# Moving the gate-chunk loads from the sync queue to the GpSimd queue, and retuning the step schedule around the gate build

A Trainium2 kernel in raw Bass, reviewed for correctness before it was run.

## The reference

~~~python
import jax, jax.numpy as jnp
from jax import lax
import numpy as np
D_MODEL = 1024
BATCH = 1
SEQ = 128
DEPTH = 1
DEC_BATCH = 1
DEC_SEQ = 512
PAST_LEN = 128
GRID_W = 64
EPS = 1e-6
FOURIER_GROUPS = 8
FOURIER_GROUP_DIM = 128
FOURIER_DIM = FOURIER_GROUPS * FOURIER_GROUP_DIM
D_INNER = 2 * D_MODEL
HEAD_DIM = 64
N_HEADS = D_INNER // HEAD_DIM
N_GROUPS = 4
HEADS_PER_GROUP = N_HEADS // N_GROUPS
D_STATE = 128
GN = N_GROUPS * D_STATE
CONV_DIM = D_INNER + 2 * GN
CONV_W = 5
CHUNK = 128
COL_Z = FOURIER_DIM
COL_XBC = COL_Z + D_INNER
COL_DT = COL_XBC + CONV_DIM
COL_GATE = COL_DT + 2 * N_HEADS
D_IN_PROJ = COL_GATE + 2 * D_MODEL
PEER_HEADS = 8
N_KEYS = 128
N_EXPERTS = N_KEYS * N_KEYS
D_KEY = 256
HALF_KEY = D_KEY // 2
TOPK = 16
TOKEN_BLOCK = 128
kernel_name = 'hybrid_fnet_ssd_peer_diffusion_step'
def _rmsnorm(x, w):
    xf = x.astype(jnp.float32)
    y = xf * lax.rsqrt(jnp.mean(xf * xf, axis=-1, keepdims=True) + EPS)
    return (y * w.astype(jnp.float32)).astype(x.dtype)
def _grid_posemb(rows, dtype):
    r = jnp.repeat(jnp.arange(rows, dtype=jnp.float32), GRID_W)
    col = jnp.tile(jnp.arange(GRID_W, dtype=jnp.float32), rows)
    quarter = D_MODEL // 4
    omega = 1.0 / (10000.0 ** (jnp.arange(quarter, dtype=jnp.float32) / quarter))
    ar = r[:, None] * omega
    ac = col[:, None] * omega
    return jnp.concatenate([jnp.sin(ar), jnp.cos(ar), jnp.sin(ac), jnp.cos(ac)], axis=-1).astype(dtype)
def _fourier_mix(u):
    b, L, _ = u.shape
    ug = u.astype(jnp.float32).reshape(b, L, FOURIER_GROUPS, FOURIER_GROUP_DIM)
    f = jnp.fft.fft2(ug, axes=(1, 3), norm='ortho').real
    return f.reshape(b, L, FOURIER_DIM).astype(u.dtype)
def _centred_dwconv(u, w, bias):
    pad = CONV_W // 2
    L = u.shape[1]
    up = jnp.pad(u, ((0, 0), (pad, pad), (0, 0)))
    out = bias
    for k in range(CONV_W):
        out = out + up[:, k:k + L] * w[k]
    return out
def _ssd_scan(x, dt_raw, Bm, Cm, a_log, dt_bias, d_skip, h0):
    f32 = jnp.float32
    b, L = x.shape[:2]
    nc = L // CHUNK
    dt = jax.nn.softplus(dt_raw.astype(f32) + dt_bias.astype(f32))
    dA = dt * (-jnp.exp(a_log.astype(f32)))
    xf = x.astype(f32)
    xc = (xf * dt[..., None]).reshape(b, nc, CHUNK, N_GROUPS, HEADS_PER_GROUP, HEAD_DIM)
    dAc = dA.reshape(b, nc, CHUNK, N_GROUPS, HEADS_PER_GROUP)
    Bc = Bm.astype(f32).reshape(b, nc, CHUNK, N_GROUPS, D_STATE)
    Cc = Cm.astype(f32).reshape(b, nc, CHUNK, N_GROUPS, D_STATE)
    cs = jnp.cumsum(dAc, axis=2)
    lower = jnp.tril(jnp.ones((CHUNK, CHUNK), dtype=bool))[:, :, None, None]
    seg = cs[:, :, :, None] - cs[:, :, None, :]
    decay_in = jnp.exp(jnp.where(lower, seg, -jnp.inf))
    cb = jnp.einsum('bclgn,bcsgn->bclsg', Cc, Bc)
    y_diag = jnp.einsum('bclsg,bclsgr,bcsgrp->bclgrp', cb, decay_in, xc)
    decay_to_end = jnp.exp(cs[:, :, -1:] - cs)
    chunk_states = jnp.einsum('bctgn,bctgr,bctgrp->bcgrpn', Bc, decay_to_end, xc)
    chunk_decay = jnp.exp(cs[:, :, -1])
    def carry_state(h, inp):
        st, dec = inp
        return h * dec[..., None, None] + st, h
    h_init = h0.astype(f32).reshape(b, N_GROUPS, HEADS_PER_GROUP, HEAD_DIM, D_STATE)
    h_last, h_enter = lax.scan(carry_state, h_init,
                               (jnp.moveaxis(chunk_states, 1, 0), jnp.moveaxis(chunk_decay, 1, 0)))
    h_enter = jnp.moveaxis(h_enter, 0, 1)
    y_off = jnp.einsum('bctgn,bcgrpn,bctgr->bctgrp', Cc, h_enter, jnp.exp(cs))
    y = (y_diag + y_off).reshape(b, L, N_HEADS, HEAD_DIM) + d_skip.astype(f32)[:, None] * xf
    return y, h_last.reshape(b, N_HEADS, HEAD_DIM, D_STATE)
def _ssd_branch(u_z, u_xbc, u_dt, w_conv, b_conv, a_log, dt_bias, d_skip, w_norm, h0):
    b, L = u_xbc.shape[:2]
    xbc = jax.nn.silu(_centred_dwconv(u_xbc, w_conv, b_conv))
    x = xbc[..., :D_INNER].reshape(b, L, N_HEADS, HEAD_DIM)
    Bm = xbc[..., D_INNER:D_INNER + GN].reshape(b, L, N_GROUPS, D_STATE)
    Cm = xbc[..., D_INNER + GN:].reshape(b, L, N_GROUPS, D_STATE)
    rev = lambda t: jnp.flip(t, axis=1)
    y_f, h_f = _ssd_scan(x, u_dt[..., :N_HEADS], Bm, Cm, a_log[0], dt_bias[0], d_skip[0], h0[:, 0])
    y_b, h_b = _ssd_scan(rev(x), rev(u_dt[..., N_HEADS:]), rev(Bm), rev(Cm),
                         a_log[1], dt_bias[1], d_skip[1], h0[:, 1])
    y = (y_f + rev(y_b)).reshape(b, L, D_INNER)
    y = _rmsnorm(y * jax.nn.silu(u_z.astype(jnp.float32)), w_norm).astype(u_z.dtype)
    return y, jnp.stack([h_f, h_b], axis=1)
def _token_mixer(h, h0, w_in, w_conv, b_conv, a_log, dt_bias, d_skip, ssd_norm, w_fourier, w_ssd_out, w_out):
    b, L, _ = h.shape
    proj = h @ w_in
    a_out = _fourier_mix(proj[..., :FOURIER_DIM]) @ w_fourier
    s_y, h_fin = _ssd_branch(proj[..., COL_Z:COL_XBC], proj[..., COL_XBC:COL_DT], proj[..., COL_DT:COL_GATE],
                             w_conv, b_conv, a_log, dt_bias, d_skip, ssd_norm, h0)
    b_out = s_y @ w_ssd_out
    gates = jax.nn.sigmoid(proj[..., COL_GATE:].astype(jnp.float32)).reshape(b, L, 2, D_MODEL)
    merged = (gates[:, :, 0] * a_out.astype(jnp.float32) + gates[:, :, 1] * b_out.astype(jnp.float32)).astype(h.dtype)
    return merged @ w_out, h_fin
def _peer(h, w_query, sub_keys, expert_u, expert_v):
    shape = h.shape
    blocks = h.reshape(-1, TOKEN_BLOCK, D_MODEL)
    def block_fn(xb):
        t = xb.shape[0]
        q = (xb @ w_query).reshape(t, PEER_HEADS, 2, HALF_KEY)
        s = jnp.einsum('thik,hink->thin', q, sub_keys).astype(jnp.float32)
        v_half, i_half = lax.top_k(s, TOPK)
        cand = (v_half[:, :, 0, :, None] + v_half[:, :, 1, None, :]).reshape(t, PEER_HEADS, TOPK * TOPK)
        cand_idx = (i_half[:, :, 0, :, None] * N_KEYS + i_half[:, :, 1, None, :]).reshape(t, PEER_HEADS, TOPK * TOPK)
        top_v, top_pos = lax.top_k(cand, TOPK)
        idx = jnp.take_along_axis(cand_idx, top_pos, axis=-1)
        g = jax.nn.softmax(top_v, axis=-1)
        u = expert_u[idx]
        act = jax.nn.gelu(jnp.einsum('thkd,td->thk', u, xb).astype(jnp.float32))
        v = expert_v[idx]
        return jnp.einsum('thk,thkd->td', (g * act).astype(xb.dtype), v)
    return lax.map(block_fn, blocks).reshape(shape)
def _layer(x, cond, h0, lw):
    (w_ada, b_ada, n_mix_pre, n_mix_post, n_ffn_pre, n_ffn_post, w_in, w_conv, b_conv, a_log, dt_bias,
     d_skip, ssd_norm, w_fourier, w_ssd_out, w_out, peer_query, peer_sub_keys, peer_u, peer_v) = lw
    m = jax.nn.silu(cond.astype(jnp.float32)) @ w_ada.astype(jnp.float32) + b_ada.astype(jnp.float32)
    m = m.astype(x.dtype)[:, None, :]
    shift1, scale1, gate1, shift2, scale2, gate2 = jnp.split(m, 6, axis=-1)
    h = _rmsnorm(x, n_mix_pre) * (1 + scale1) + shift1
    mix, h_fin = _token_mixer(h, h0, w_in, w_conv, b_conv, a_log, dt_bias, d_skip, ssd_norm,
                              w_fourier, w_ssd_out, w_out)
    x = x + gate1 * _rmsnorm(mix, n_mix_post)
    h = _rmsnorm(x, n_ffn_pre) * (1 + scale2) + shift2
    x = x + gate2 * _rmsnorm(_peer(h, peer_query, peer_sub_keys, peer_u, peer_v), n_ffn_post)
    return x, h_fin
def setup_inputs(seed: int = 0) -> dict:
    key = jax.random.key(seed)
    ks = jax.random.split(key, 32)
    f32 = jnp.float32
    nrm = lambda k, shape, s: jax.random.normal(k, shape, f32) * s
    dt0 = jnp.exp(jax.random.uniform(ks[14], (DEPTH, 2, N_HEADS), f32, np.log(1e-3), np.log(1e-1)))
    return {
        'x_prompt': nrm(ks[0], (BATCH, SEQ, D_MODEL), 1.0),
        'x_sample': nrm(ks[1], (DEC_BATCH, DEC_SEQ, D_MODEL), 1.0),
        'state_ssd': nrm(ks[2], (DEC_BATCH, DEPTH, 2, N_HEADS, HEAD_DIM, D_STATE), 0.1),
        'c': nrm(ks[3], (DEC_BATCH, D_MODEL), 1.0),
        'c_ctx': nrm(ks[4], (D_MODEL,), 1.0),
        'w_ada': nrm(ks[5], (DEPTH, D_MODEL, 6 * D_MODEL), 0.3 * D_MODEL ** -0.5),
        'b_ada': nrm(ks[6], (DEPTH, 6 * D_MODEL), 0.02),
        'norm_mix_pre': 1.0 + nrm(ks[7], (DEPTH, D_MODEL), 0.02),
        'norm_mix_post': 1.0 + nrm(ks[8], (DEPTH, D_MODEL), 0.02),
        'norm_ffn_pre': 1.0 + nrm(ks[9], (DEPTH, D_MODEL), 0.02),
        'norm_ffn_post': 1.0 + nrm(ks[10], (DEPTH, D_MODEL), 0.02),
        'w_in': nrm(ks[11], (DEPTH, D_MODEL, D_IN_PROJ), D_MODEL ** -0.5),
        'w_conv': nrm(ks[12], (DEPTH, CONV_W, CONV_DIM), CONV_W ** -0.5),
        'b_conv': nrm(ks[13], (DEPTH, CONV_DIM), 0.02),
        'a_log': jnp.log(jax.random.uniform(ks[15], (DEPTH, 2, N_HEADS), f32, 1.0, 16.0)),
        'dt_bias': dt0 + jnp.log(-jnp.expm1(-dt0)),
        'd_skip': 1.0 + nrm(ks[16], (DEPTH, 2, N_HEADS), 0.1),
        'ssd_norm': 1.0 + nrm(ks[17], (DEPTH, D_INNER), 0.02),
        'w_fourier': nrm(ks[18], (DEPTH, FOURIER_DIM, D_MODEL), FOURIER_DIM ** -0.5),
        'w_ssd_out': nrm(ks[19], (DEPTH, D_INNER, D_MODEL), D_INNER ** -0.5),
        'w_out': nrm(ks[20], (DEPTH, D_MODEL, D_MODEL), D_MODEL ** -0.5),
        'peer_query': nrm(ks[21], (DEPTH, D_MODEL, PEER_HEADS * D_KEY), D_MODEL ** -0.5),
        'peer_sub_keys': nrm(ks[22], (DEPTH, PEER_HEADS, 2, N_KEYS, HALF_KEY), HALF_KEY ** -0.5),
        'peer_u': nrm(ks[23], (DEPTH, N_EXPERTS, D_MODEL), D_MODEL ** -0.5),
        'peer_v': nrm(ks[24], (DEPTH, N_EXPERTS, D_MODEL), D_MODEL ** -0.5),
    }
def reference(x_prompt, x_sample, state_ssd, c, c_ctx, w_ada, b_ada, norm_mix_pre, norm_mix_post,
              norm_ffn_pre, norm_ffn_post, w_in, w_conv, b_conv, a_log, dt_bias, d_skip, ssd_norm,
              w_fourier, w_ssd_out, w_out, peer_query, peer_sub_keys, peer_u, peer_v):
    rows = x_sample.shape[1] // GRID_W
    ctx = x_prompt
    lat = x_sample + _grid_posemb(rows, x_sample.dtype)[None]
    zero_state = jnp.zeros((x_prompt.shape[0], 2, N_HEADS, HEAD_DIM, D_STATE), jnp.float32)
    ctx_states = []
    for l in range(DEPTH):
        lw = (w_ada[l], b_ada[l], norm_mix_pre[l], norm_mix_post[l], norm_ffn_pre[l], norm_ffn_post[l],
              w_in[l], w_conv[l], b_conv[l], a_log[l], dt_bias[l], d_skip[l], ssd_norm[l],
              w_fourier[l], w_ssd_out[l], w_out[l], peer_query[l], peer_sub_keys[l], peer_u[l], peer_v[l])
        ctx, h_ctx = _layer(ctx, c_ctx[None, :], zero_state, lw)
        ctx_states.append(h_ctx.astype(x_prompt.dtype))
        lat, _ = _layer(lat, c, state_ssd[:, l], lw)
    y_prompt = ctx
    y_sample = lat
    new_state_ssd = jnp.stack(ctx_states, axis=1)
    return (y_prompt, y_sample, new_state_ssd)
_drawn_inputs = setup_inputs
def setup_inputs(seed=0):
    import zlib
    import numpy as np
    out = dict(_drawn_inputs(seed))
    spreads = {}
    factors = {'state_ssd': 3.555,
     'norm_mix_post': 4.766,
     'norm_ffn_post': 8.0,
     'd_skip': 2.868,
     'ssd_norm': 4.597}
    for name, (base, spread) in spreads.items():
        noise = np.random.default_rng([zlib.crc32(name.encode()), seed]).standard_normal(out[name].shape)
        drawn = base * np.exp(spread * noise) if base else spread * noise
        out[name] = __import__('jax').numpy.asarray(drawn.astype(out[name].dtype))
    for name, factor in factors.items():
        out[name] = (out[name] * factor).astype(out[name].dtype)
    return out
~~~

## The kernel before

This version passed the check below.

Parts that the change does not touch are left out, as marked.

~~~python
from contextlib import ExitStack, contextmanager
import numpy as np
import concourse.bass as bass
from concourse import mybir
from concourse.bass import ds
F32 = mybir.dt.float32
BF16 = mybir.dt.bfloat16
U32 = mybir.dt.uint32
I32 = mybir.dt.int32
ACT = mybir.ActivationFunctionType
ALU = mybir.AluOpType
AX = mybir.AxisListType
P = 128
D = 1024
KT = D // P
NT = 5
LAT = (NT - 1) * P
TOK = NT * P
HEADS, HD, NG = 32, 64, 4
HG = HEADS // NG
GC = HG * HD
DI = HEADS * HD
TAPS = 5
COL_Z, COL_X = 1024, 3072
COL_B, COL_C = COL_X + DI, COL_X + DI + NG * P
COL_DT = COL_X + DI + 2 * NG * P
COL_GATE = COL_DT + 2 * HEADS
D_IN = COL_GATE + 2 * D
PH, TOPK, NKEY = 8, 16, 128
EPS = 1e-6
GELU_C, GELU_A = float(np.sqrt(2 / np.pi)), 0.044715
NEG = -1e30
LOWEST = -3.0e38
NS = NT * PH
SH1, SC1, GA1, SH2, SC2, GA2 = range(6)
JOB_ADA, JOB_XBC, JOB_U, JOB_TAIL = 0, 12, 20, 22
CTX, LAT4 = (0,), (1, 2, 3, 4)
STAGES = ("GB0", "SO0", "SO1", "GB1", "SO2", "SO3", "WO0", "WO1")
TAIL = ([("c", n) for n in ("Z0", "Z1", "Z2", "Z3", "FO0", "FO1", "GA0", "GA1") + STAGES]
# ... lines 40 to 42 left out
TILES = {"c": CTX, "l": LAT4}
JOB = {job: JOB_TAIL + i for i, job in enumerate(TAIL)}
# ... lines 45 to 51 left out
Q = product_numbers()
# ... lines 53 to 61 left out
G = gate_numbers()
def g_end(who, name):
    return G[who, name] + len(TILES[who])
SQ_Y = {(0, j): j + 1 for j in range(4)}
SQ_Y.update({(t, j): 8 + 4 * j + t - 1 for j in range(4) for t in LAT4})
SQ_M = {(0, 0): 5, (0, 1): 6}
SQ_X = {0: 7}
WO_ORDER = (3, 4, 1, 2)
for n_, t_ in enumerate(WO_ORDER):
    SQ_M[t_, 0], SQ_M[t_, 1], SQ_X[t_] = 24 + 3 * n_, 25 + 3 * n_, 26 + 3 * n_
ROOT_Y = {"c": 1, "l": 4}
ROOT_M, ROOT_N = {0: 2}, {0: 3}
# ... lines 74 to 80 left out
XB_UNITS = 7
EVEN = LAT // 2 + 1
LEAD = 20
CSTEPS = PH * TOPK + LEAD
WITH = {"FO1": (1, 1, 1, 1), "GA0": (1, 1, 1, 1), "GA1": (1, 1, 1, 1), "Z0": (2, 2, 2, 2), "Z1": (2, 2, 2, 2),
        "Z2": (2, 2, 2, 2), "Z3": (2, 2, 2, 2), "GB0": (3, 3, 3, 3), "SO0": (2, 2, 2, 2), "SO1": (2, 2, 2, 2),
        "GB1": (3, 3, 3, 3), "SO2": (2, 2, 2, 2), "SO3": (2, 2, 2, 2), "WO0": (2, 2, 2, 2), "WO1": (2, 2, 2, 2)}
TOPS_AT = {2: 2, 8: 3, 14: 4, 20: 5, 26: 6, 32: 7}
# ... lines 89 to 98 left out
GATES, GATES_DONE, STEPS_DONE = gates_before()
PICKS = PH * TOPK
APART, WHOLE = (1, 2), (3, 4)
GATHERED = 3 * PICKS
APART_LEAD = 40
V_ROWS, U_ROWS, LATE_ROWS = (0, 1, 2, 3), (4, 5, 6, 7), (6, 7, 8, 9)
def row_slot(kind, k):
    j = k - PICKS
    if kind == "u":
        if j < 0:
            return U_ROWS[k % 4]
        return (U_ROWS + V_ROWS)[j % 8] if j < 32 else LATE_ROWS[j % 4]
    late = k - (GATHERED - APART_LEAD)
    return V_ROWS[k % 4] if late < 0 else (V_ROWS + LATE_ROWS)[late % 8]
ROW_ORDER = ([row for j in range(PICKS + LEAD) for row in [("u", j)] * (j < PICKS) + [("v", j - LEAD)] * (j >= LEAD)]
             + [row for j in range(2 * PICKS + APART_LEAD)
                for row in [("u", PICKS + j)] * (j < 2 * PICKS) + [("v", PICKS + j - APART_LEAD)] * (j >= APART_LEAD)])
def turns(slots):
    seen, number, before = {}, [], []
    for k, slot in enumerate(slots):
        before.append(seen.get(slot, (0, None))[1])
        seen[slot] = (seen.get(slot, (0, None))[0] + 1, k)
        number.append(seen[slot][0])
    return number, before
ROW_TURN, ROW_BEFORE = turns([row_slot(kind, k) for kind, k in ROW_ORDER])
ROW_NUMBER = {row: n for n, row in enumerate(ROW_ORDER)}
ASTEPS = 2 * PICKS + APART_LEAD
CTX_BESIDE = (5, 5, 5, 5, 4, 4, 0, 0)
APART_BESIDE = (0, 0, 0, 0, 0, 8, 8, 8)
APART_TOP_BESIDE = {3: 0, 5: 1, 7: 2}
APART_TOP_AT = {16 * n - 9: n for n in range(3, 2 * PH)}
APART_EARLY = 34
SOFTMAX_AT = 8
UNITS = 64
UNIT = 4
HOTS = 4
APART_BUILD = [int(u % 6 == 1) for u in range(UNITS)]
APART_BETWEEN = 104
HALF = NKEY // 2
FIRST_ORDER = list(range(0, 32)) + list(range(56, 64)) + list(range(32, 56))
SECOND_ORDER = list(range(HALF))
NSLOT = 6
BLOCKS = ([("u", i) for i in FIRST_ORDER]
          + [blk for i in SECOND_ORDER for blk in (("v", i), ("u", HALF + i))]
          + [("v", HALF + i) for i in SECOND_ORDER])
B_SLOT = ([n % NSLOT for n in range(HALF)] + [n % NSLOT for n in range(2 * HALF)] + [n % NSLOT for n in range(HALF)])
B_TURN, B_BEFORE = turns(B_SLOT)
B_NUMBER = {blk: n for n, blk in enumerate(BLOCKS)}
U_ORDER = FIRST_ORDER + [HALF + i for i in SECOND_ORDER]
S_NUMBER = {i: n for n, i in enumerate(U_ORDER)}
def after_step(n):
    return 16 * n + 24
START_1 = sum(APART_BESIDE) + APART_EARLY
START_BETWEEN = START_1 + sum(APART_BUILD)
START_LAST = START_BETWEEN + APART_BETWEEN
def gates_of_apart():
    at = {}
    for n in range(2 * PH):
        step = after_step(n)
        if step < START_1:
            where = ("first", 54 + 4 * n)
        elif step < START_BETWEEN:
            where = ("build", (step - START_1) * UNITS // sum(APART_BUILD))
        elif step < START_LAST:
            where = ("between", (step - START_BETWEEN) * HALF // APART_BETWEEN)
        else:
            where = ("last",)
        at.setdefault(where, []).append(PH + n)
    return at
APART_GATES = gates_of_apart()
GROUPS, IN_GROUP = 8, 2 * P // 8
CHUNK = 4
MULT_LAG = 20
def mults_at():
    at = {}
    for n in range(HALF):
        at.setdefault(START_BETWEEN + (MULT_LAG + n) * APART_BETWEEN // HALF, []).append(n)
    return at
MULTS_AT = mults_at()
GATE_BANKS = (6, 7, 0, 1, 2, 3)
NORM_STEP = max(PICKS + APART_LEAD, START_LAST)
NORM_TOPS = PH + min(n for j, n in APART_TOP_AT.items() if j > NORM_STEP)
RESULT_1_AT = NORM_STEP + 8
BESIDE = {2: 3, 5: 4, 8: 5}
THIRDS = (0, 3, 6, KT)
COPY_AT = {u + 1: i for u, i in BESIDE.items()}
CONV_AT = {2: 2, 4: 3, 7: 4}
SILU_AT = {1: 0, 2: 1, 3: 2, 5: 3, 8: 4}
FOURIER_BESIDE = {0: 3, 1: 4, 2: 5, 3: 6, 4: 7, 6: 8, 8: 9}
TURN = (4, 3, 2, 1, 0)
STATES = [(1, 4), (1, 3), (1, 2), (1, 0), (0, 0), (0, 1), (0, 2), (0, 3)]
def loaded(n):
    slot, turn = n % 2, n // 2
    extra = 0
    if slot == 1 and n >= JOB_XBC:
        extra = min((n - JOB_XBC) // 2 + 1, NG)
    return 16 * (turn + 1 + extra)
# ... lines 196 to 213 left out
def layer_kernel(nc, a, outs):
    y_out, st_out = outs
    with ExitStack() as ctx:
        def sb(name, shape, dt=F32):
            return ctx.enter_context(nc.sbuf_tensor(name, shape, dt))
        def sem(name):
            return ctx.enter_context(nc.semaphore(name))
        bank = [ctx.enter_context(nc.psum_tensor(f"bank{i}", [P, 512], F32)) for i in range(8)]
# ... lines 222 to 241 left out
        KB = 256
        arena = sb("arena", [P, 200 * KB])
        def at(kb, n):
            o = int(kb * KB)
            assert o + n <= 200 * KB, (kb, n)
            return arena[:, o:o + n]
# ... lines 248 to 253 left out
        Y = Yf.rearrange("p (j t c) -> p j t c", j=4, t=NT)
# ... lines 255 to 260 left out
        BT, CT = at(114.5, TOK), at(117, TOK)
# ... lines 262 to 266 left out
        H = at(165.75, 8 * 512).rearrange("p (d s c) -> p d s c", d=2, s=4)
# ... lines 268 to 275 left out
        FT = at(158, KT * TOK).rearrange("p (k t) -> p k t", k=KT)
# ... lines 277 to 331 left out
        staged = [at(20 + 8 * i, HALF * IN_GROUP).rearrange("p (i t) -> p i t", i=HALF) for i in range(2)]
        gates_in = [at(131.25 + 4 * i, GROUPS * CHUNK * IN_GROUP).rearrange("p (g i t) -> p g i t", g=GROUPS, i=CHUNK)
                    for i in range(2)]
        blocks = [at(20 + 4 * i, D) for i in range(NSLOT)]
        Aw = at(44, HALF * 2 * P).rearrange("p (i t) -> p i t", i=HALF)
        def entries(which, n, count=1):
# ... lines 338 to 340 left out
        IDX, DTAB, WTAB = range(3)
# ... lines 342 to 356 left out
        S = {}
        def s(name):
            if name not in S:
                S[name] = sem(name)
            return S[name]
        NAMES = ("consts_in x_in pos_in w_free tm_full tm_free tr_full tr_free cond_ready ada_rows ada_done coef_ready "
# ... lines 363 to 368 left out
                 "vc_used pv_done out_ready out_done ew_done gw_done tw_full tw_out ieq_done ihot_done jhot_done "
                 "g_full g_done gs_staged gm_done s_full s_out av_done dve act waited")
        for nm in NAMES.split():
            s(nm)
        w_in = [sem("w_slot0_in"), sem("w_slot1_in")]
        row_in = [sem(f"row_slot{i}_in") for i in range(10)]
        staged_out = [sem(f"staged_slot{i}_out") for i in range(2)]
        gates_sem = [sem(f"gates_slot{i}_in") for i in range(2)]
        b_in = [sem(f"block_slot{i}_in") for i in range(NSLOT)]
        gates_far = nc.dram_tensor("gates_far", (GROUPS, P, HALF * IN_GROUP), F32).ap()
        block = ctx.enter_context(nc.Block())
        win = a["w_in"].rearrange("(k p) n -> p k n", p=P)
        CONSTS = ["shp", "sel", "cond", "ada_b", "norms", "ssd_norm", "conv_w", "conv_b", "a_log", "dt_bias", "d_skip"]
        def wait_alone(eng, semaphore, value):
            eng.wait_ge(semaphore, value)
            if not isinstance(value, int):
                eng.sem_inc(s("waited"), 1)
        @block.sync
        def _(sp):
# ... lines 388 to 394 left out
            def load(n, src, cols, first=False, k=KT, off=0):
                if not first:
                    wait_alone(sp, s("w_free"), n - 1)
                dst = ring[n % 2 if isinstance(n, int) else load.slot]
                dst = dst.rearrange("p (k c) -> p k c", k=k)[:, :, off:off + cols]
                sp.dma_start(dst, src).then_inc(w_in[n % 2 if isinstance(n, int) else load.slot], 16)
            wada = a["w_ada"].rearrange("(k p) n -> p k n", p=P)
            load(0, wada[:, :, 0:512], 512, True)
# ... lines 403 to 436 left out
            def slot_free(n):
# ... lines 438 to 440 left out
                who, name = TAIL[n - 2 - JOB_TAIL]
                if name[0] == "Q" and who == "c":
                    sp.wait_ge(s("ch_full"), 6 * NG + int(name[1]) + 1)
                elif name[0] == "Q":
                    sp.wait_ge(s("fq_full"), 8 * int(name[1]) + 8)
                elif who == "l" and name[:2] == "WO":
                    sp.wait_ge(s("tm_full"), q_end("l", "WO1"))
                else:
                    sp.wait_ge(s("tm_full"), q_end(who, name))
            def load_tail(who, name):
                n, j = JOB[who, name], int(name[-1])
                slot_free(n)
                wide = slice(512 * j, 512 * j + 512)
# ... lines 454 to 482 left out
            load_tail("l", "WO1")
            sp.wait_ge(s("tr_full"), T_ML + 8)
            sp.dma_start(pos1, a["pos"].rearrange("(t p) c -> p t c", p=P)).then_inc(s("pos1_in"), 16)
            load_tail("l", "Q0")
            load_tail("l", "Q1")
            sp.wait_ge(s("tm_full"), q_end("l", "WO1"))
            sp.dma_start(keys_l, a["keys"]).then_inc(s("keys_l_in"), 16)
            load_tail("l", "Q2")
            load_tail("l", "Q3")
            def block_free(n):
                before = B_BEFORE[n]
                if before is None:
                    last = {JOB["l", f"Q{j}"] % 2: j for j in range(4)}
                    sp.wait_ge(s("fq_full"), 8 * last[0 if n < 4 else 1] + 8)
                    return
                kind, i = BLOCKS[before]
                if kind == "u":
                    sp.wait_ge(s("s_full"), S_NUMBER[i] + 1)
                else:
                    sp.wait_ge(s("av_done"), i + 1)
            def load_block(n):
                kind, i = BLOCKS[n]
                block_free(n)
                if HALF <= n < HALF + NSLOT and B_SLOT[n] >= 4:
                    sp.wait_ge(s("g_full"), UNITS)
                src = a["peer_ut"][i] if kind == "u" else a["peer_v"][NKEY * i:NKEY * i + NKEY, :]
                sp.dma_start(blocks[B_SLOT[n]], src).then_inc(b_in[B_SLOT[n]], 16)
            far = gates_far.rearrange("g p (i t) -> p g i t", i=HALF)
            def load_gates(c):
                if c >= 2:
                    sp.wait_ge(s("gm_done"), CHUNK * (c - 1))
                sp.dma_start(gates_in[c % 2], far[:, :, CHUNK * c:CHUNK * c + CHUNK, :]).then_inc(gates_sem[c % 2], 16)
            for n in range(HALF):
                load_block(n)
            for q in range(GROUPS):
                sp.wait_ge(s("gs_staged"), (IN_GROUP // UNIT) * (q + 1))
                sp.dma_start(gates_far[q], staged[q % 2].rearrange("p i t -> p (i t)")).then_inc(staged_out[q % 2], 16)
            for q in range(2):
                sp.wait_ge(staged_out[q], 8 * GROUPS)
            chunks = iter(range(HALF // CHUNK))
            for n in range(HALF, len(BLOCKS)):
                load_block(n)
                passed = (n - HALF) // 2 if n < 3 * HALF else HALF + (n - 3 * HALF) // 2
                if n == HALF + NSLOT:
                    load_gates(next(chunks))
                    load_gates(next(chunks))
                if n % 2 and passed >= MULT_LAG + 7 and (passed - MULT_LAG - 7) % CHUNK == 0:
                    c = next(chunks, None)
                    if c is not None:
                        load_gates(c)
            for c in chunks:
                load_gates(c)
            sp.wait_ge(s("out_done"), 16 * NT)
            sp.wait_ge(s("cst_out"), NG * 32 + 16)
        @block.tensor
        def _(pe):
            for nm in ("y_full",):
                pe.nop().then_inc(s(nm), 1)
            mm = nc.tensor.matmul
            def need(n):
                pe.wait_ge(w_in[n % 2], loaded(n))
            pe.wait_ge(s("cond_ready"), 1)
            pe.wait_ge(s("consts_in"), 16 * len(CONSTS))
            def ada_rows(n, slot, first=False):
                pe.wait_ge(w_in[slot], (n - slot) * 8 + 16)
                if not first:
                    pe.wait_ge(s("ada_rows"), n - 1)
                w = ring[slot].rearrange("p (k c) -> p k c", k=KT)
                for k in range(KT):
                    last = mm(bank[slot][0:2, :], cond[:, k, :], w[:, k, :], start=(k == 0), stop=(k == KT - 1))
                last.then_inc(s("w_free"), 1)
            ada_rows(0, 0, True)
            ada_rows(1, 1, True)
            with pe.Fori(1, 6) as i:
                ada_rows(i * 2, 0)
                ada_rows(i * 2 + 1, 1)
            for m in range(48):
                if m % 4 == 0:
                    pe.wait_ge(s("ada_rows"), m // 4 + 1)
                last = nc.tensor.transpose(bank[7][:, 2 * m:2 * m + 2], adar[0:2, m * P:(m + 1) * P], ident[0:2, 0:2])
            last.then_inc(s("ada_done"), 1)
            def transpose_unit(u, blocks, bk=None):
                if not isinstance(u, int) or u >= 2:
                    pe.wait_ge(s("tr_free"), u - 1)
                b = bank[5 + (u % 2 if bk is None else bk)]
                for i, blk in enumerate(blocks):
                    last = nc.tensor.transpose(b[:, i * P:(i + 1) * P], blk, ident)
# ... lines 570 to 575 left out
            def xbc_tile(g, i, thirds=(0, 1, 2)):
# ... lines 577 to 579 left out
                if i == 4:
                    pe.wait_ge(w_in[1], g * 32 + loaded(JOB_XBC + 1))
                if thirds[0] == 0 and (i or not isinstance(g, int)):
                    pe.wait_ge(s("ch_free"), g * 6 + i)
                w = ring[i // 4].rearrange("p (k c) -> p k c", k=KT)
# ... lines 585 to 628 left out
            def scan_group(g, overlap):
# ... lines 630 to 671 left out
                for u in range(2 * NT):
                    c, hq = divmod(u, 2)
                    if u + 1 < 2 * NT:
                        decay_rows(u + 1)
                    if overlap and u < 9:
                        xbc_tile(g + 1, 3 + u // 3, (u % 3,))
                    if not overlap and u in FOURIER_BESIDE:
                        beside(FOURIER_BESIDE[u])
                    if c and not hq:
                        pe.wait_ge(s("cb_done"), g + 1)
                        pe.wait_ge(s("y_free"), g * NT + c + 1)
# ... lines 683 to 686 left out
                    pe.wait_ge(s("m_done"), g * 10 + u + 1)
                    if c >= 2 and not hq:
                        pe.wait_ge(s("y_free"), g * NT + c)
                    for j in range(4):
# ... lines 691 to 861 left out
            def queries(half, pair):
                n = query_unit(half, pair)
                if half % 4 == 0 and pair == 0:
                    need(JOB["l", f"Q{half // 4}"])
                if n >= 4:
# ... lines 867 to 899 left out
            def s_block(i):
                n, number = S_NUMBER[i], B_NUMBER["u", i]
                pe.wait_ge(b_in[B_SLOT[number]], 16 * B_TURN[number])
                if n >= 2:
                    pe.wait_ge(s("s_out"), n - 1)
                ut = blocks[B_SLOT[number]].rearrange("p (k j) -> p k j", k=KT)
                for k in range(KT):
                    last = mm(bank[4 + n % 2][:, 0:2 * P], ut[:, k, :], h2Tp[1][:, k, :], start=(k == 0), stop=(k == KT - 1))
                last.then_inc(s("s_full"), 1)
            def turn_tables():
                pe.wait_ge(s("gw_done"), 1)
# ... lines 911 to 924 left out
            def v_block(i):
                number = B_NUMBER["v", i]
                pe.wait_ge(b_in[B_SLOT[number]], 16 * B_TURN[number])
                if i >= HALF:
                    pe.wait_ge(s("gm_done"), i - HALF + 1)
                v = blocks[B_SLOT[number]]
                for t in range(2):
# ... lines 932 to 941 left out
            for u in range(UNITS):
                build_unit(u)
            pe.wait_ge(s("g_done"), UNITS)
            pe.wait_ge(s("gs_staged"), UNITS)
            for i in SECOND_ORDER:
                v_block(i)
# ... lines 948 to 951 left out
        def _(act):
            A = nc.scalar.activation
# ... lines 954 to 1005 left out
            def scan_exps(g, overlap):
# ... lines 1007 to 1019 left out
                for e in range(20):
# ... lines 1021 to 1034 left out
                    if not overlap and e == 1:
                        take_fourier(1)
                    if not overlap and d and u == 0:
                        take_fourier(2)
                    if not overlap and d and u - 1 in FOURIER_BESIDE:
                        take_fourier(FOURIER_BESIDE[u - 1])
            for i in range(6):
# ... lines 1042 to 1052 left out
            def square(n, src, col, dst=None):
                if n >= 3:
                    act.wait_ge(s("sq_done"), n - 2)
                A(dump[n % 2] if dst is None else dst, src, ACT.Square, accum_out=stat[:, col:col + 1]).then_inc(s("sq_done"), 1)
            def root(cols, n):
                act.wait_ge(s("var"), n)
# ... lines 1059 to 1074 left out
            def take_wo(who, name, t, i):
                j = int(name[-1])
                q = out_product(t, j) if t else Q[who, name]
                act.wait_ge(s("tm_full"), q + 1)
# ... lines 1079 to 1259 left out
            def take_s(n, i):
                act.wait_ge(s("s_full"), n + 1)
                if i >= HALF:
                    act.wait_ge(s("av_done"), i - HALF + 1)
# ... lines 1264 to 1285 left out
            def take_gates(u):
                first = UNIT * u % IN_GROUP
                if not first and u * UNIT >= 2 * IN_GROUP:
                    act.wait_ge(staged_out[u * UNIT // IN_GROUP % 2], 16 * (u * UNIT // IN_GROUP // 2))
                act.wait_ge(s("g_done"), u + 1)
                A(staged[u * UNIT // IN_GROUP % 2][:, :, first:first + UNIT],
# ... lines 1292 to 1299 left out
            for u in range(HOTS):
                weigh_i(u)
            for u in range(UNITS):
                take_gates(u)
                if u + HOTS < UNITS:
                    weigh_i(u + HOTS)
                for item in APART_GATES.get(("build", u), []):
# ... lines 1307 to 1336 left out
            store(2, 5)
        @block.gpsimd
        def _(pool):
            TT = nc.gpsimd.tensor_tensor
            with pool.Fori(0, NG) as g:
                x8 = [xtok[:, c, :].rearrange("p (r w) -> p r w", r=HG) for c in range(NT)]
                pool.wait_ge(s("tabs_ready"), 1)
                wait_alone(pool, s("y_full"), g * 10 + 1)
                for k, (d, c) in enumerate(STATES):
                    if k < 4:
                        wait_alone(pool, s("tr_free"), g * XB_UNITS + T_XB + TURN.index(c) + 1)
                    TT(xd[:, k, :].rearrange("p (r w) -> p r w", r=HG), x8[c],
                       dtd[:, c, ds(g * HG + 32 * d, HG)].unsqueeze(2).broadcast_to([P, HG, HD]),
                       ALU.mult).then_inc(s("xd_ready"), 1)
                def decay_dt(u):
                    c, hq = divmod(u, 2)
                    wait_alone(pool, s("e_done"), g * 20 + 2 * u + 2)
                    eb = Ee[:, 2 * (u % 2) + 1]
                    TT(eb, eb, dt_[:, c, ds(g * HG + 32 + 4 * hq, 4)].unsqueeze(2).broadcast_to([P, 4, P]),
                       ALU.mult).then_inc(s("eb_ready"), 1)
                def x_skip(c):
                    wait_alone(pool, s("y_free"), g * NT + c + 1)
                    TT(xD.rearrange("p (r w) -> p r w", r=HG), x8[c],
                       dsum[:, ds(g * HG, HG)].unsqueeze(2).broadcast_to([P, HG, HD]),
# ... lines 1361 to 1365 left out
            def row_free(kind, k):
                before = ROW_BEFORE[ROW_NUMBER[kind, k]]
                if before is not None:
                    kind_before, k_before = ROW_ORDER[before]
                    pool.wait_ge(s("u_used" if kind_before == "u" else "vc_used"), k_before + 1)
            def u_row(k):
                row_free("u", k)
                slot = row_slot("u", k)
                nc.gpsimd.indirect_dma_start(
                    rowbuf[slot], None, a["peer_u"],
                    bass.IndirectOffsetOnAxis(ap=entries(IDX, k), axis=0)).then_inc(row_in[slot], 16)
            def v_row(k):
                row_free("v", k)
                slot = row_slot("v", k)
                nc.gpsimd.indirect_dma_start(
                    rowbuf[slot], None, a["peer_v"],
                    bass.IndirectOffsetOnAxis(ap=entries(IDX, k), axis=0)).then_inc(row_in[slot], 16)
            pool.wait_ge(s("sc_free"), 4)
            for j in range(CSTEPS):
                if j < PICKS:
                    if j % TOPK == 0:
                        pool.wait_ge(s("topk_done"), j // TOPK + 1)
                    u_row(j)
                if j == LEAD - 1:
                    pool.wait_ge(s("tm_full"), q_end("l", "FO1"))
                if j >= LEAD:
                    v_row(j - LEAD)
            asteps = iter(range(ASTEPS))
            def rows_of_apart(n):
                for _ in range(n):
                    j = next(asteps, None)
                    if j is None:
                        return
                    if j < 2 * PICKS:
                        if j % TOPK == 0:
                            pool.wait_ge(s("topk_done"), PH + j // TOPK + 1)
                        if j == 32:
                            pool.wait_ge(s("out_done"), 16)
                        u_row(PICKS + j)
                    if j >= APART_LEAD:
                        v_row(PICKS + j - APART_LEAD)
            rows_of_apart(START_1)
            def gate_block(n):
                pool.wait_ge(s("s_out"), HALF + n + 1)
                pool.wait_ge(gates_sem[n // CHUNK % 2], 16 * (n // CHUNK // 2 + 1))
                part = Aw[:, n, :].rearrange("p (g t) -> p g t", g=GROUPS)
                TT(part, part, gates_in[n // CHUNK % 2][:, :, n % CHUNK, :], ALU.mult).then_inc(s("gm_done"), 1)
            rows_of_apart(START_BETWEEN - START_1)
            for j in range(START_BETWEEN, ASTEPS):
                rows_of_apart(1)
                for n in MULTS_AT.get(j, []):
                    gate_block(n)
        @block.vector
        def _(dve):
            for nm in ("y_free",):
                dve.nop().then_inc(s(nm), 1)
            V = nc.vector
            TT, TS, STT, CP = V.tensor_tensor, V.tensor_scalar, V.scalar_tensor_tensor, V.tensor_copy
            ch = Chain(dve, s("dve"))
            def rstd(cols, n, std_sem, var_sem, turn=1):
                TS(cols, cols, 1.0 / n, EPS, ALU.mult, ALU.add).then_inc(s(var_sem), 1)
                dve.wait_ge(s(std_sem), turn)
            dve.wait_ge(s("consts_in"), 16 * len(CONSTS))
            CP(identb[:], ident)
            CP(selb[:], sel[:])
            CP(iota16[:], shp[:, 6, 0:TOPK])
            V.memset(eps[:], EPS)
            CP(maskb[:], shp[:, 4:6, :]).then_inc(s("identb_ready"), 1)
            TT(dsum[:], hrow[:, 2, 0:HEADS], hrow[:, 2, HEADS:], ALU.add)
            dve.wait_ge(s("x_in"), 16 * NT)
            dve.wait_ge(s("pos_in"), 64)
            for t in range(1, NT):
                TT(x0[:, t, :], x0[:, t, :], pos0[:, t - 1, :], ALU.add).then_inc(s("x_ready"), 1)
            dve.wait_ge(s("ssq1"), NT)
            rstd(stat[:, 0:NT], D, "std1", "var1")
            ch(V.reciprocal(stat[:, 0:NT], stat[:, 0:NT]))
            dve.wait_ge(s("x_ready"), NT - 1)
            for t in range(NT):
                TS(x0[:, t, :], x0[:, t, :], stat[:, t:t + 1], None, ALU.mult).then_inc(s("xn_ready"), 1)
            dve.wait_ge(s("ada_done"), 1)
# ... lines 1446 to 1472 left out
            STT(tmp, v, -1.0, v, ALU.mult, ALU.min).then_inc(s("v_ready"), 1)
            TS(dt_, v, 0.0, None, ALU.max)
            ch(TS(hrow[:, 0, :], hrow[:, 0, :], -1.0, None, ALU.mult))
            dve.wait_ge(s("softp"), 1)
# ... lines 1477 to 1508 left out
            def scan_group(g, overlap):
# ... lines 1510 to 1524 left out
                for k, (d, c) in enumerate(STATES):
# ... lines 1526 to 1532 left out
                    else:
                        dve.wait_ge(s("st_full"), g * 8 + k + 1)
                        CP(cst[:, d, :], bank[k % 2][:, :]).then_inc(s("st_free"), 1)
                    if k == 2 and overlap:
                        convolve(g + 1, 1)
                def chunk_out(c):
# ... lines 1539 to 1551 left out
                for u in range(2 * NT):
# ... lines 1553 to 1560 left out
                    TT(Mm[:, u % 2], ef, cbT[:, c, :].unsqueeze(1).broadcast_to([P, 4, P]),
                       ALU.mult).then_inc(s("m_done"), 1)
                    if not hq:
                        if c:
                            chunk_out(c - 1)
                    if overlap and u in CONV_AT:
                        convolve(g + 1, CONV_AT[u])
                chunk_out(NT - 1)
# ... lines 1569 to 1590 left out
            def merge(who, name):
                j = int(name[-1])
                for i, t in enumerate(TILES[who]):
                    n = G[who, name] + i
# ... lines 1595 to 1604 left out
            def rstd_y(first, end, turn):
                dve.wait_ge(s("sq_done"), max(SQ_Y[t, 3] for t in range(first, end)))
                cols = stat[:, 30 + first:30 + end]
                ch(V.tensor_reduce(cols, stat[:, 10 + 4 * first:10 + 4 * end].rearrange("p (t j) -> p t j", j=4), AX.X, ALU.add))
# ... lines 1609 to 1624 left out
            def best16(vals, idx, src, src2):
                ch(V.max(vals[:, 0:8], src))
                V.max_index(idx[:, 0:8], vals[:, 0:8], src)
                ch(V.match_replace(src2, vals[:, 0:8], src, LOWEST))
                ch(V.max(vals[:, 8:16], src2))
                ch(V.max_index(idx[:, 8:16], vals[:, 8:16], src2))
            def top(item):
# ... lines 1632 to 1646 left out
                best16(tv, tp, cand, cand2)
                over = entries(DTAB, item * TOPK, TOPK) if t not in WHOLE else d_w[:, t - 3, TOPK * h:TOPK * h + TOPK]
                TS(over, tv, tv[:, 0:1], None, ALU.subtract)
                TS(tij[:, 0:16], tp, 4, None, ALU.logical_shift_right)
# ... lines 1651 to 1690 left out
            def context_step(j):
                if j < PH * TOPK:
                    u_dot(j)
                if LEAD - 1 <= j < CSTEPS - 1 and j % TOPK == LEAD - 1 - TOPK:
                    weights(j // TOPK - 1)
                    dve.wait_ge(s("w_done"), j // TOPK)
                if j >= LEAD:
                    v_add(j - LEAD)
                if j in TOPS_AT:
                    top(TOPS_AT[j])
            steps = iter(range(CSTEPS))
            def context_steps(n):
                for _ in range(n):
                    j = next(steps, None)
                    if j is not None:
                        context_step(j)
            def beside(who, name, i):
# ... lines 1708 to 1761 left out
            for n, t in enumerate(WO_ORDER):
# ... lines 1763 to 1765 left out
                make_h2(t, mix(t), h2a[:, t - 1, :] if t in APART else mix(t))
            asteps = iter(range(ASTEPS))
            def apart_steps(n):
                for _ in range(n):
                    j = next(asteps, None)
                    if j is None:
                        return
                    if j < 2 * PICKS:
                        u_dot(PICKS + j)
                    if j >= APART_LEAD:
                        if j % TOPK == APART_LEAD % TOPK:
                            weights(PH + (j - APART_LEAD) // TOPK)
                        v_add(PICKS + j - APART_LEAD)
                    if j in APART_TOP_AT:
                        if APART_TOP_AT[j] == NORM_TOPS - PH:
                            dve.wait_ge(s("pv_done"), 2)
                        top(PH + APART_TOP_AT[j])
                    if j == ASTEPS - 8:
                        results_whole()
                    if j == RESULT_1_AT:
                        result(1, pv_a[0], row(3, 1), 2, 1)
            def result(t, pv, gain, done, n):
                dve.wait_ge(s("pv_done"), done)
                ch(V.reciprocal(pstat[:, n, 2:3], pstat[:, n, 1:2]))
                ch(STT(pv, pv, pstat[:, n, 2:3], gain, ALU.mult, ALU.mult))
                TT(x1(t), pv, x1(t), ALU.add).then_inc(s("out_ready"), 1)
            def results_whole():
                for t in WHOLE:
                    dve.wait_ge(s("pv_done"), 2 + t)
                    ch(V.reciprocal(pstat[:, t, 2:3], pstat[:, t, 3:4]))
                    for half in range(2):
                        part = slice(512 * half, 512 * half + 512)
                        ch(STT(pv_a[0][:, part], bank[2 * (t - 3) + half][:, :], pstat[:, t, 2:3], row(3, 1)[:, part],
                               ALU.mult, ALU.mult))
                    TT(x1(t), pv_a[0], x1(t), ALU.add).then_inc(s("out_ready"), 1)
            def weigh_whole():
                dve.wait_ge(s("ew_done"), 1)
                by_head = d_w.rearrange("p t (h k) -> p (t h) k", h=PH)
                ch(V.tensor_reduce(sums_w, by_head, AX.X, ALU.add))
                ch(V.reciprocal(sums_w, sums_w))
                TT(by_head, by_head, sums_w.unsqueeze(2).broadcast_to([P, 2 * PH, TOPK]), ALU.mult).then_inc(s("gw_done"), 1)
            def equal(u):
                if u >= HOTS:
                    dve.wait_ge(s("g_full"), u - HOTS + 1)
                for w, hot, done in ((0, hot_i, "ieq_done"), (1, hot_j, "jhot_done")):
                    if w and u < HOTS:
                        dve.wait_ge(s("s_full"), HALF)
                    TT(hot[u % HOTS], iota.unsqueeze(1).broadcast_to([P, UNIT, P]),
                       turned_w[:, w, UNIT * u:UNIT * u + UNIT].unsqueeze(2).broadcast_to([P, UNIT, P]),
                       ALU.is_equal).then_inc(s(done), 1)
            def gate_unit(u):
                dve.wait_ge(s("g_full"), u + 1)
                if u == 0:
                    dve.wait_ge(s("s_out"), HALF)
                part = Aw[:, :, UNIT * u:UNIT * u + UNIT]
                TT(part, part, bank[GATE_BANKS[u % 6]][:, :].rearrange("p (t i) -> p i t", t=UNIT)[:, 0:HALF, :],
                   ALU.mult).then_inc(s("g_done"), 1)
            def build():
                for u in range(HOTS):
                    equal(u)
                for u in range(UNITS):
                    apart_steps(APART_BUILD[u])
                    gate_unit(u)
                    if u + HOTS < UNITS:
                        equal(u + HOTS)
            context_steps(4)
            for h in range(PH):
                top(3 * PH + h)
                top(4 * PH + h)
                context_steps(CTX_BESIDE[h])
                if h in APART_TOP_BESIDE:
                    top(PH + APART_TOP_BESIDE[h])
                if h == 6:
                    result(0, pv_c, row(3, 0), 1, 0)
                apart_steps(APART_BESIDE[h])
            apart_steps(SOFTMAX_AT)
            weigh_whole()
            apart_steps(APART_EARLY - SOFTMAX_AT)
            dve.wait_ge(s("tw_out"), 1)
            build()
# ... lines 1846 to 1892 left out
def kernel(**inputs):
# ... lines 1894 to 1897 left out
    args = {k: nc.dram_tensor(f"in_{k}", v.shape, mybir.dt.from_np(v.dtype), kind="ExternalInput").ap()
            for k, v in arrays.items()}
    outs = (nc.dram_tensor("y_out", (TOK, D), F32, kind="ExternalOutput").ap(),
            nc.dram_tensor("state_out", (2, P, DI), F32, kind="ExternalOutput").ap())
# ... lines 1902 to 1907 left out
~~~

## The change

The gate chunks that come back from `gates_far` are now loaded by the GpSimd engine, which also consumes them, so the sync queue only streams expert blocks and never stalls on `gm_done`. The first two chunks are prefetched a few steps into the between phase. Each later chunk is requested as soon as its buffer has been multiplied. More apart steps move into the build phase, the top-k items run earlier, and the vector engine starts its `hot_j` tables once the blocks in slots 4 and 5 have been consumed.

~~~diff
--- before.py
+++ after.py
@@ -125,15 +125,15 @@
 ASTEPS = 2 * PICKS + APART_LEAD
 CTX_BESIDE = (5, 5, 5, 5, 4, 4, 0, 0)
 APART_BESIDE = (0, 0, 0, 0, 0, 8, 8, 8)
 APART_TOP_BESIDE = {3: 0, 5: 1, 7: 2}
-APART_TOP_AT = {16 * n - 9: n for n in range(3, 2 * PH)}
-APART_EARLY = 34
+APART_TOP_AT = {16 * n - 14: n for n in range(3, 2 * PH)}
+APART_EARLY = 27
 SOFTMAX_AT = 8
 UNITS = 64
 UNIT = 4
 HOTS = 4
-APART_BUILD = [int(u % 6 == 1) for u in range(UNITS)]
+APART_BUILD = [int(u % 4 == 2 and u < 60) for u in range(UNITS)]
 APART_BETWEEN = 104
 HALF = NKEY // 2
 FIRST_ORDER = list(range(0, 32)) + list(range(56, 64)) + list(range(32, 56))
 SECOND_ORDER = list(range(HALF))
@@ -506,33 +506,17 @@
                 if HALF <= n < HALF + NSLOT and B_SLOT[n] >= 4:
                     sp.wait_ge(s("g_full"), UNITS)
                 src = a["peer_ut"][i] if kind == "u" else a["peer_v"][NKEY * i:NKEY * i + NKEY, :]
                 sp.dma_start(blocks[B_SLOT[n]], src).then_inc(b_in[B_SLOT[n]], 16)
-            far = gates_far.rearrange("g p (i t) -> p g i t", i=HALF)
-            def load_gates(c):
-                if c >= 2:
-                    sp.wait_ge(s("gm_done"), CHUNK * (c - 1))
-                sp.dma_start(gates_in[c % 2], far[:, :, CHUNK * c:CHUNK * c + CHUNK, :]).then_inc(gates_sem[c % 2], 16)
             for n in range(HALF):
                 load_block(n)
             for q in range(GROUPS):
                 sp.wait_ge(s("gs_staged"), (IN_GROUP // UNIT) * (q + 1))
                 sp.dma_start(gates_far[q], staged[q % 2].rearrange("p i t -> p (i t)")).then_inc(staged_out[q % 2], 16)
             for q in range(2):
                 sp.wait_ge(staged_out[q], 8 * GROUPS)
-            chunks = iter(range(HALF // CHUNK))
             for n in range(HALF, len(BLOCKS)):
                 load_block(n)
-                passed = (n - HALF) // 2 if n < 3 * HALF else HALF + (n - 3 * HALF) // 2
-                if n == HALF + NSLOT:
-                    load_gates(next(chunks))
-                    load_gates(next(chunks))
-                if n % 2 and passed >= MULT_LAG + 7 and (passed - MULT_LAG - 7) % CHUNK == 0:
-                    c = next(chunks, None)
-                    if c is not None:
-                        load_gates(c)
-            for c in chunks:
-                load_gates(c)
             sp.wait_ge(s("out_done"), 16 * NT)
             sp.wait_ge(s("cst_out"), NG * 32 + 16)
         @block.tensor
         def _(pe):
@@ -1404,18 +1388,29 @@
                         u_row(PICKS + j)
                     if j >= APART_LEAD:
                         v_row(PICKS + j - APART_LEAD)
             rows_of_apart(START_1)
+            far = gates_far.rearrange("g p (i t) -> p g i t", i=HALF)
+            def load_gates(c):
+                if c >= 2:
+                    pool.wait_ge(s("gm_done"), CHUNK * (c - 1))
+                nc.gpsimd.dma_start(gates_in[c % 2], far[:, :, CHUNK * c:CHUNK * c + CHUNK, :]).then_inc(gates_sem[c % 2], 16)
             def gate_block(n):
                 pool.wait_ge(s("s_out"), HALF + n + 1)
                 pool.wait_ge(gates_sem[n // CHUNK % 2], 16 * (n // CHUNK // 2 + 1))
                 part = Aw[:, n, :].rearrange("p (g t) -> p g t", g=GROUPS)
                 TT(part, part, gates_in[n // CHUNK % 2][:, :, n % CHUNK, :], ALU.mult).then_inc(s("gm_done"), 1)
             rows_of_apart(START_BETWEEN - START_1)
             for j in range(START_BETWEEN, ASTEPS):
                 rows_of_apart(1)
+                if j == START_BETWEEN + 12:
+                    for q in range(2):
+                        pool.wait_ge(staged_out[q], 8 * GROUPS)
+                        load_gates(q)
                 for n in MULTS_AT.get(j, []):
                     gate_block(n)
+                    if n % CHUNK == CHUNK - 1 and n // CHUNK + 2 < HALF // CHUNK:
+                        load_gates(n // CHUNK + 2)
         @block.vector
         def _(dve):
             for nm in ("y_free",):
                 dve.nop().then_inc(s(nm), 1)
@@ -1808,9 +1803,9 @@
                 if u >= HOTS:
                     dve.wait_ge(s("g_full"), u - HOTS + 1)
                 for w, hot, done in ((0, hot_i, "ieq_done"), (1, hot_j, "jhot_done")):
                     if w and u < HOTS:
-                        dve.wait_ge(s("s_full"), HALF)
+                        dve.wait_ge(s("s_full"), max(n + 1 for n in range(HALF) if B_SLOT[n] >= 4))
                     TT(hot[u % HOTS], iota.unsqueeze(1).broadcast_to([P, UNIT, P]),
                        turned_w[:, w, UNIT * u:UNIT * u + UNIT].unsqueeze(2).broadcast_to([P, UNIT, P]),
                        ALU.is_equal).then_inc(s(done), 1)
             def gate_unit(u):
~~~

## The check

The check is the build for the chip, then a run in the instruction-level simulator with its race detector on. The run must end, and the outputs must be finite and agree with the reference within bounds. The ways it can end:

A. it passes
B. a data race: two accesses to the same memory (SBUF, PSUM or DRAM) that nothing orders, a PSUM bank conflict among them
C. a semaphore race: a wait that different increments can meet, or an increment or clear that is not ordered with a wait and can change what the wait sees
D. deadlock or hang: instructions wait on each other for ever, whether the build finds the cycle, the simulator stops, or the run times out
E. NaN or inf turns up in an output or on the way
F. wrong values: finite, but they differ from the reference by more than the check allows
G. a read of memory that was never written or still holds another tile's data, or an access out of bounds
H. the build refuses the kernel: no space, an operand or instruction that the hardware rules do not allow, or a check of the builder such as low-precision accumulation
I. the chip stops the program with an error

## The review, before the run

**Schedule numbers.** `START_1` = 24+27 = 51. `APART_BUILD` has 15 ones (u = 2, 6, …, 58), so `START_BETWEEN` = 66, `START_LAST` = 170, `NORM_STEP` = 170 and `RESULT_1_AT` = 178.
- Tops run at steps 34, 50, 66, …, 226, earlier than before. The `topk_done` waits at j = 16n are therefore easier to meet.
- `NORM_TOPS` stays 20. Its top and `result(1, …)` now share step 178, and both wait for `pv_done` 2. ACT's item PH+10 needs dots only up to step 175, so no cycle shows.
- Item PH+2 moves to ("build", 21). Its dots end at step 47, before the build, and its weights are wanted at step 72. This is safe.

**`hot_j` wait.** The new expression gives 60, since n = 59 is the last first-half block with slot ≥ 4. Slots 4 and 5 span 36–44 KB. Their next loads, n = 68 and 69, wait `g_full` 64. `gate_unit(0)` still waits `s_out` HALF before touching `Aw`. This is safe if `hot_j` occupies those two slots, as the wait on sync suggests.

**Gate buffers.** `load_gates(c+2)` follows `gate_block(4c+3)` and waits `gm_done` ≥ 4(c+1), so buffer reuse is ordered. `gates_sem[c % 2]` gets one 16 per load, and the next load on it starts only after the previous count was awaited. All 16 chunks are issued.

**Earlier tenants of the `gates_in` area.** Sync used to pass `g_full` 64 first. Pool at j = 78 must free the row of u step 74, and the vector engine reaches that step only after `gate_unit(63)`, which waits `g_full` 64. This is ordered.

**Deadlock.** Pool stops at j = 78 for `staged_out`, with rows through 78 already issued. The build needs rows only through 65, so staging can finish. Sync no longer waits on `gm_done`, which removes an edge.

**DRAM `gates_far`, the least trusted place.** Sync writes groups 0..7 with `sp.dma_start(gates_far[q], …).then_inc(staged_out[q % 2], 16)`. Even groups count on `staged_out[0]`, odd groups on `staged_out[1]`. The old code awaited both semaphores at 64 before any load. The new code interleaves the waits with the loads:

`for q in range(2): pool.wait_ge(staged_out[q], 8 * GROUPS); load_gates(q)`

The index q means two different things here. For the writes it is the parity of a token group. For `load_gates` it is a chunk of experts. `far[:, :, CHUNK * c:CHUNK * c + CHUNK, :]` takes all of g, so `load_gates(0)` reads 512 bytes per partition from each of the eight groups. Before it is issued only `staged_out[0]` ≥ 64 has been seen, which covers groups 0, 2, 4 and 6. Group 7 is issued after group 6 on sync, and nothing awaited so far says it has landed.

Indirect order does not help:
- Pool's row waits reach the vector engine around step 74.
- That engine has last heard from ACT through item PH+2 at build unit 21. By then ACT had waited only for `staged_out[0]` ≥ 16.
- ACT's staging of unit 63 and sync's following DMA have no path to Pool before j = 78.
- The path through `s_out` arrives with the first `gate_block` at j = 98, after the load.

The Trainium skill's DMA page says that neither a shared engine nor a shared queue orders a dependent transfer; only the completed semaphore does. Here even the queues differ. In time, group 7 has probably landed by step 78, so values may come out right. The detector should still find the write of `gates_far[7]` and the read by `load_gates(0)` unordered. Awaiting both semaphores before the first load closes it.

**Shapes and dtypes.** The moved DMA has the same access patterns, so the GpSimd queue can carry it.

Chances: A 13%, B 75%, C 3%, D 4%, E 1%, F 2%, G 1%, H 1%, I 0%.

Forecast: B

## The result

The version failed with a data race.

~~~text
RaceCondition: Single-core race (core 0)
READ(gates_far) without proper synchronization with prior op WRITE(gates_far) that updates staged_slot1_out to 64, but this READ only waited on staged_slot1_out >= 48. Both are SDMA packets (numbered per (queue, engine) ring, over the whole run, in the order their producers registered them): prior is packets on HWDGE queue of SP (qSPDynamicHW) engines 0,1,2,3,4,5,6,7,8,9,10,11,12,13,14,15 (#181 on engine 0); current is packets on SWDGE queue 0 (qPoolDynamic) engines 0,1,2,3,4,5,6,7,8,9,10,11,12,13,14,15 (#374 on engine 0): different DMA queues, and nothing but a waited semaphore orders packets [cut]
Prior Instruction I-442 :  SP DMACopy wait:S[gs_staged]>=64 out=[dt.float32@gates_far_set+1835008:[[2048, 128], [1, 2048]]] in=[dt.float32@arena_set+7168:[[51200, 128], [1, 2048]]] queue=qSPDynamicHW mode=Copy oob_is_err=True cce_op=AluOpType.bypass single_packet=False ant_dge_precooked=True  update:S[staged_slot1_out]+=16
Current Instruction I-10678 :  PL DMACopy wait:S[staged_slot0_out]>=64 out=[dt.float32@arena_set+33600:[[51200, 128], [128, 8], [1, 128]]] in=[dt.float32@gates_far_set:[[2048, 128], [262144, 8], [1, 128]]] queue=qPoolDynamic mode=Copy oob_is_err=True cce_op=AluOpType.bypass single_packet=False ant_dge_precooked=False  update:S[gates_slot0_in]+=16
~~~

## The repair

A later version passed the same check. Against the failing version:

~~~diff
--- before.py
+++ after.py
@@ -1399,19 +1399,20 @@
                 pool.wait_ge(gates_sem[n // CHUNK % 2], 16 * (n // CHUNK // 2 + 1))
                 part = Aw[:, n, :].rearrange("p (g t) -> p g t", g=GROUPS)
                 TT(part, part, gates_in[n // CHUNK % 2][:, :, n % CHUNK, :], ALU.mult).then_inc(s("gm_done"), 1)
             rows_of_apart(START_BETWEEN - START_1)
             for j in range(START_BETWEEN, ASTEPS):
                 rows_of_apart(1)
                 if j == START_BETWEEN + 12:
                     for q in range(2):
                         pool.wait_ge(staged_out[q], 8 * GROUPS)
-                        load_gates(q)
+                    load_gates(0)
+                    load_gates(1)
                 for n in MULTS_AT.get(j, []):
                     gate_block(n)
                     if n % CHUNK == CHUNK - 1 and n // CHUNK + 2 < HALF // CHUNK:
                         load_gates(n // CHUNK + 2)
         @block.vector
         def _(dve):
             for nm in ("y_free",):
                 dve.nop().then_inc(s(nm), 1)
             V = nc.vector
~~~

## Why

**What is written where.** The sync queue writes the gate tables to DRAM one token group at a time. The line is `sp.dma_start(gates_far[q], staged[q % 2].rearrange("p i t -> p (i t)")).then_inc(staged_out[q % 2], 16)`, with q from 0 to 7. Groups 0, 2, 4 and 6 raise `staged_out[0]` to 64. Groups 1, 3, 5 and 7 raise `staged_out[1]` to 64. Both counts, at `8 * GROUPS` = 64, show that all of `gates_far` has landed.

**What is read.** `load_gates(c)` reads `far[:, :, CHUNK * c:CHUNK * c + CHUNK, :]`. That is four expert blocks (values of i) from every one of the eight groups, so every chunk depends on both semaphores.

**The fault.** The old sync code waited for both semaphores in one loop and loaded afterwards. The new code on the GpSimd engine puts the load inside that loop:

`pool.wait_ge(staged_out[q], 8 * GROUPS)`
`load_gates(q)`

In the first trip the engine waits for `staged_out[0]` and then issues `load_gates(0)`. The wait for `staged_out[1]` comes only in the second trip. So chunk 0 is read with only the even groups known complete by a direct wait.

**The message.** The prior write goes to offset 1835008, which is 7 × 262144, so it is group 7. It waits `gs_staged` ≥ 64 and brings `staged_slot1_out` to 64. The current read starts at offset 0 with pattern `[262144, 8], [1, 128]`: eight groups, 128 floats each, so chunk 0. Its destination offset 33600 is 131.25 × 256, which is `gates_in[0]`. Its only printed wait is `S[staged_slot0_out]>=64`.

The detector credits the read with `staged_slot1_out` ≥ 48, so groups 1, 3 and 5 were ordered indirectly. The likely path is ACT's wait in `take_gates`. At u = 56 it asks for `staged_out[1]` ≥ 16 × (7 // 2) = 48, and `weigh_i(u + HOTS)` follows it. Through the tensor and vector engines that can reach the GpSimd engine's row waits. Part of this path lies in left-out lines, so it is an inference. No such path covers group 7, since the highest count that `take_gates` asks of `staged_out[1]` is 48.

**The repair.** The loop now holds only the waits, and `load_gates(0)` and `load_gates(1)` follow it. Both counts reach 64 before either load is issued, so all eight writes have completed. This is a real cure: the missing wait now precedes the access.

Only the move of chunk 0 matters. `load_gates(1)` already came after both waits in the failing version. Later chunks are issued later in the same program and are covered as well. The repair leaves the retuned `APART_TOP_AT`, `APART_EARLY`, `APART_BUILD` and the `hot_j` wait as they were. The repaired version passed with them, so they do not cause a failure in this check.

**Not settled.** The run stopped at the race, so it does not show whether the values would have been wrong.

## On a chip

The fault is real on a chip: the Trainium skill's page "DMA: Bandwidth & Descriptors" says that nothing orders DMAs across the 16 engines, that a shared queue or engine does not order a dependent transfer, and that only the full completion count shows that data has landed. If group 7's write were still in flight, chunk 0 could carry old bytes of `gates_far` for the last 32 of the 256 tokens, with no error raised. Whether the write would in practice land first was not run.

## The review in hindsight

The review forecast B and named the exact pair: the write of `gates_far[7]` and the read by `load_gates(0)`. The deciding step was seeing that the index q "means two different things here": the parity of a token group in the wait, and a chunk of experts across all groups in the load.

One supporting step was wrong. It said the vector engine "has last heard from ACT through item PH+2 at build unit 21. By then ACT had waited only for `staged_out[0]` ≥ 16." The count at unit 21 is right, but the vector engine hears from ACT later than that: the tool credits the read with `staged_slot1_out` ≥ 48. ACT's loop shows the probable route: `take_gates(u)` is followed by `weigh_i(u + HOTS)` in every trip with `u + HOTS < UNITS`, which presumably feeds the build the vector engine waits on through `g_full`, and `take_gates` at u = 56 waits for exactly 48. The forecast survived because group 7 needs 64.

## What to carry to other kernels

When a transfer moves to another queue, list every semaphore that the source region of each load depends on, and check that all of them are awaited, directly or indirectly, before that load. A loop that waits on one semaphore and loads one chunk per trip is right only if every write that a chunk depends on is known complete, directly or indirectly, before its own load. If writes are split along one axis and reads along another, so that each read crosses every written slice, every read needs every write to be known complete.
